# A change to a kernel

A Trainium2 kernel in raw Bass. Each change is traced through the code before it is run; then its result is given, and at the end why.

## The inputs

From the reference program:

~~~python
D_MODEL = 2048
BATCH = 1
SEQ = 1024
DEPTH = 2
CHUNK = 64
WINDOW = 128
WINDOW_CHUNKS = WINDOW // CHUNK
HEAD_DIM = 64
N_Q_HEADS = 16
N_KV_HEADS = 2
Q_PER_KV = N_Q_HEADS // N_KV_HEADS
D_ATTN = N_Q_HEADS * HEAD_DIM
D_KV = N_KV_HEADS * HEAD_DIM
D_RNN = 1024
N_RNN_BLOCKS = 16
RNN_BLOCK = D_RNN // N_RNN_BLOCKS
D_MIX = D_ATTN + D_RNN
D_IN = D_ATTN + 2 * D_KV + D_ATTN + D_RNN + D_RNN
CONV_WIDTH = 4
LRU_C = 8.0
ROPE_THETA = 10000.0
EPS = 1e-6
NEG_INF = -1e30
kernel_name = "hymba_swa_sink_rglru_hybrid"
_drawn_inputs = setup_inputs
def setup_inputs(seed: int = 0) -> dict:
    key = jax.random.key(seed)
    ks = jax.random.split(key, 16)
    f32 = jnp.float32
    x = jax.random.normal(ks[0], (BATCH, SEQ, D_MODEL), f32)
    norm_gain = 1.0 + 0.01 * jax.random.normal(ks[1], (DEPTH, D_MODEL), f32)
    w_in = jax.random.normal(ks[2], (DEPTH, D_MODEL, D_IN), f32) * D_MODEL ** -0.5
    conv_w = jax.random.normal(ks[3], (DEPTH, CONV_WIDTH, D_RNN), f32) * CONV_WIDTH ** -0.5
    conv_b = 0.01 * jax.random.normal(ks[4], (DEPTH, D_RNN), f32)
    w_rgate = jax.random.normal(ks[5], (DEPTH, N_RNN_BLOCKS, RNN_BLOCK, RNN_BLOCK), f32) * RNN_BLOCK ** -0.5
    b_rgate = 0.01 * jax.random.normal(ks[6], (DEPTH, D_RNN), f32)
    w_igate = jax.random.normal(ks[7], (DEPTH, N_RNN_BLOCKS, RNN_BLOCK, RNN_BLOCK), f32) * RNN_BLOCK ** -0.5
    b_igate = 0.01 * jax.random.normal(ks[8], (DEPTH, D_RNN), f32)
    a_c = jax.random.uniform(ks[9], (DEPTH, D_RNN), f32, minval=0.9, maxval=0.999)
    a0 = a_c ** (1.0 / LRU_C)
    lru_param = jnp.log(a0) - jnp.log1p(-a0)
    sinks = jax.random.normal(ks[10], (DEPTH, N_Q_HEADS), f32)
    w_out = jax.random.normal(ks[11], (DEPTH, D_MIX, D_MODEL), f32) * D_MIX ** -0.5
    final_gain = 1.0 + 0.01 * jax.random.normal(ks[12], (D_MODEL,), f32)
    return {"x": x, "norm_gain": norm_gain, "w_in": w_in, "conv_w": conv_w, "conv_b": conv_b,
            "w_rgate": w_rgate, "b_rgate": b_rgate, "w_igate": w_igate, "b_igate": b_igate,
            "lru_param": lru_param, "sinks": sinks, "w_out": w_out, "final_gain": final_gain}
def setup_inputs(seed=0):
    import zlib
    import numpy as np
    out = dict(_drawn_inputs(seed))
    spreads = {}
    factors = {'norm_gain': 8.0,
     'b_rgate': 8.0,
     'b_igate': 8.0,
     'sinks': 8.0,
     'final_gain': 33.621,
     'conv_b': 3.488}
    for name, (base, spread) in spreads.items():
        noise = np.random.default_rng([zlib.crc32(name.encode()), seed]).standard_normal(out[name].shape)
        drawn = base * np.exp(spread * noise) if base else spread * noise
        out[name] = __import__('jax').numpy.asarray(drawn.astype(out[name].dtype))
    for name, factor in factors.items():
        out[name] = (out[name] * factor).astype(out[name].dtype)
    return out
~~~

## The kernel

This version passes the check below. Parts that the changes do not touch are left out, as marked.

~~~python
from contextlib import ExitStack
import numpy as np
import concourse.bass as bass
from concourse import mybir
F32 = mybir.dt.float32
F32R = mybir.dt.float32r
ALU = mybir.AluOpType
ACT = mybir.ActivationFunctionType
AX_X = mybir.AxisListType.X
P = 128
DEPTH = 2
D = 2048
SEQ = 1024
TOK = 512
HALVES = SEQ // TOK
HD = 64
CH = 64
NCH = TOK // CH
KT = D // P
AT = 8
RT = 8
NKV = 2
TPK = AT // NKV
CW = 4
GW = 256
KU = 2
UPG = KT // KU
# ... lines 28 to 35 stand in the diff
STORES_A = ((0, 4), (4, 8), (8, 12), (12, 16))
# ... lines 37 to 39 left out
LAST = HALVES - 1
# ... lines 41 to 51 left out
STREAM = [(g, j) for j in range(5) for g in range(2)] + [(g, j) for g in range(2) for j in range(5, UPG)]
# ... lines 53 to 62 stand in the diff
LEAD = ((0, 0, 0, None), (1, 0, 1, 1), (3, 1, 1, 0), (2, 1, 0, 2))
LATE_OF = ((4, 0, 0, None), (5, 0, 1, None), (6, 1, 0, 3))
A11, S2, S3, S1, A12, S4, A22, A21 = range(8)
WHOLE = {A11: 0, A12: 1, A21: 2, A22: 3}
# ... lines 67 to 84 stand in the diff
    new = [("plain", *STREAM[s])] if s < 2 * UPG else beats_of(h, l, s // UPG)[s % UPG]
    BEAT[at] = list(range(len(UNIT), len(UNIT) + len(new)))
# ... lines 87 to 101 stand in the diff
def after(test):
    return 1 + max(n for n, unit in enumerate(UNIT) if test(*unit))
# ... lines 104 to 107 left out
LED = [(h, l, g) for h in range(HALVES) for l in range(DEPTH) for g in SEVEN[h, l]]
LED_AT = [[after(lambda *u: u == (h, l, "lead", g, b)) for h, l, g in LED] for b in range(4)]
# ... lines 110 to 118 stand in the diff
    return STREAM.index((GROUPS.index((what, t // 2)), UPG - 1)) + 1
SS = (12, 2)
# ... lines 121 to 127 stand in the diff
VAL = [v + 14 for v in VISIT[:NP]]
SB = 32
# ... lines 130 to 149 stand in the diff
XS = O0 + (OG - 1) * UPG + 1
GATES = [(what, 2 * g + m) for what, g in GROUPS if what in ("ga", "gr") for m in range(2)]
G0 = [slot_of(*gate) + 2 * (gate[1] % 2) for gate in GATES]
G1 = [max(G0[n] + 2, R0[t] + 14 if what == "gr" else VISIT[NP // 2 * (t // TPK + 1) + 1] + 4 + t % 2)
      for n, (what, t) in enumerate(GATES)]
# ... lines 155 to 157 left out
def build(nc, xt, w, blocks, gates, par, fgain, cossin, ident, out):
    with ExitStack() as ctx:
        def sb(name, shape, dt=F32):
            return ctx.enter_context(nc.sbuf_tensor(name, [P, *shape], dt))
        def over(name, at, shape, dt=F32R):
            return nc.alloc_sbuf_tensor_at(name, [P, *shape], dt, offset=at)
        def sem(name):
            return ctx.enter_context(nc.semaphore(name))
        operand = sb("operand", [KT, 2, TOK], F32R)
        x = sb("x", [KT, TOK])
        x_end = nc.sbuf_base
        mixed = sb("mixed", [KT, TOK])
# ... lines 170 to 177 stand in the diff
        tab = sb("tab", [2, TOK])
        xcut = sb("xcut", [2, TOK], F32R)
# ... lines 180 to 184 left out
        xr = sb("xr", [CW - 1 + TOK])
# ... lines 186 to 213 left out
        xsum = {zone: [over(f"xsum_{zone}{i}", t_at[zone][i], [2, 4, HT]) for i in range(NPAIR)] for zone in t_at}
        xraw = {zone: [over(f"xraw_{zone}{i}", t_at[zone][i] + (1 - HI_PART[zone][i]) * t_size // 2, [4, HT], F32)
# ... lines 216 to 221 stand in the diff
                q[:, 0, :, :, :].rearrange("p b t c -> p (b t c)")[:, 0:KB * HD].rearrange("p (n d) -> p n d", n=KB)]
        scaled_a = mixed[:, 0:KT // 2, :].rearrange("p k t -> p (k t)").rearrange("p (k t) -> p k t", k=KT)
        proj = [ctx.enter_context(nc.psum_tensor(f"proj{i}", [P, TOK], F32)) for i in range(4)]
# ... lines 225 to 231 left out
        w_in = [sem(f"w_in{i}") for i in range(RING)]
        gain_in = sem("gain_in")
        pars_in = sem("pars_in")
# ... lines 235 to 244 stand in the diff
        ss_done = sem("ss_done")
# ... lines 246 to 250 left out
        w_hi = sem("w_hi")
# ... lines 252 to 273 left out
        w_lo = sem("w_lo")
# ... lines 275 to 321 left out
        block = ctx.enter_context(nc.Block())
# ... lines 323 to 333 left out
        def at_t(h, l, zone, n):
            return NPAIR * ZONES.index((h, l, zone)) + n + 1
        def source(n):
# ... lines 337 to 342 stand in the diff
            return sums[SUMS[what], l, g].rearrange("r (q c) -> (r q) c", c=TOK)
        def batch_of(l, g):
            return next(n for n, (bl, first, size) in enumerate(BATCH) if bl == l and g - first in range(size))
        def bank_of(l, tile):
            return proj[2 * ((l * (PG + OG) + tile // 2) % 2) + tile % 2]
        def per_layer(h, l, count, n):
            return h * (DEPTH * count) + (l * count + n)
        def gate_buf(n):
            return mixed[:, KT - 2 + n, :] if n < 2 else gy[:, n % 2, :]
        def last_bank(half, m):
            return proj[2 * ((DEPTH * (PG + OG) - 1 + half) % 2) + m]
# ... lines 354 to 360 left out
        def _(sp_):
            def x_load(h, i):
                if i == 0:
                    for k in range(2):
# ... lines 365 to 407 stand in the diff
                                sp_.dma_start(out[h - 1, :, a:b, :], x[:, a:b, :]).then_inc(stored[a // 4], 16)
                        if s + 8 in R0:
                            j = R0.index(s + 8)
                            n = l * RT + j
                            sp_.wait_ge(gw_lo, h * (DEPTH * RT) + (n + 1))
                            sp_.dma_start(gw[:, n % GRING, :, :], gates[l, j]).then_inc(gw_in[n % GRING], 16)
                        if l == 1 and s == O0 + 12 and h == LAST:
                            sp_.wait_ge(v_done, per_layer(h, l, NP, NP))
                            sp_.dma_start(idn, ident).then_inc(idn_in, 16)
                        if l == 1 and s == O0 + 12 and h < LAST:
                            sp_.wait_ge(op_lo, at_op(h, 1, 1, KT - 1))
                            sp_.wait_ge(xsum_done, at_t(h, 1, "out", NPAIR - 1))
                            for i in range(KT // 4):
                                x_load(h + 1, i)
                        if l == 1 and s == O0 + (OG - 1) * UPG + 4 and h < LAST:
# ... lines 423 to 428 stand in the diff
            for a, b in STORES_F:
                sp_.wait_ge(fin_act, (b + 1) // 2)
                sp_.wait_ge(fin_dve, b // 2)
# ... lines 432 to 434 left out
            sp_.wait_ge(out_done_s, 16 * (len(STORES_A) + len(STORES_F)))
            for n in stored:
                sp_.wait_ge(n, 16 * LAST)
        @block.gpsimd
        def _(pool):
# ... lines 440 to 456 left out
            for n in range(len(BATCH) + 1):
# ... lines 458 to 477 left out
                if before:
                    pool.wait_ge(built[S4], 32 * n)
        @block.tensor
        def _(pe):
# ... lines 482 to 484 left out
            pe.sem_inc(s_done, 1)
# ... lines 486 to 493 stand in the diff
                if n == BEAT[h, l, 0][0]:
                    pe.wait_ge(evac, h * (DEPTH * TILES) + (l * TILES + 2))
                if g in SEVEN[h, l] and kind == "late" and j == 0:
# ... lines 497 to 522 stand in the diff
                zone = zone_of(g)
                what, m, half, t = (LEAD if kind == "lead" else LATE_OF)[j]
                if t is not None and g == next(i for i in SEVEN[h, l] if zone_of(i) == zone):
                    pe.wait_ge(xsum_lo, at_t(h, l, zone, NPAIR - 1))
                for i, pair in enumerate(JS[zone]):
                    for p, (a, b) in enumerate(((0, 0), (0, 1), (1, 0))):
# ... lines 529 to 534 left out
                        last = pe.matmul(bank_of(l, 2 * g + m)[:, HT * half:HT * half + HT],
                                         wcut[:, n % RING, a, P * i:P * i + P], src,
                                         start=(kind == "lead" and j % 2 == 0 and (i, p) == (0, 0)),
# ... lines 538 to 546 stand in the diff
                    k = KU * j + kk
# ... lines 548 to 554 stand in the diff
                if half == 0 or i < RING or i == UPG - 1:
                    last.then_inc(unit_done, 1)
# ... lines 557 to 559 left out
            def first_units():
                pe.wait_ge(evac, 4)
                for k in range(KU):
                    for s in range(2):
                        for a, b in ((0, 0), (0, 1), (1, 0)):
# ... lines 565 to 571 left out
                            for m in range(2):
                                c = k * GW + m * P
                                last = pe.matmul(proj[2 * s + m][:, :], wcut[:, s, a, c:c + P], operand[:, k, b, :],
# ... lines 575 to 610 left out
            def values(h, l, p):
                kv = 2 * p // NCH
                pe.wait_ge(pt_done, per_layer(h, l, NP, p + 1))
                if 2 * p % NCH == 0:
                    pe.wait_ge(vkey_dve, per_layer(h, l, 2 * WB, WB * (kv + 1)))
                    pe.wait_ge(vkey_act, per_layer(h, l, 2 * WB, WB * (kv + 1)))
                pe.wait_ge(exp_done, per_layer(h, l, 9 * NP, 9 * min(p + 2, NP)))
                if p > 0:
                    pe.wait_ge(attn_done, per_layer(h, l, 4 * NP, 4 * p))
                else:
                    pe.wait_ge(root_done, 3 * h + l + 1)
                gates_read = sum(r + 7 < VAL[p] for r in R0)
                if gates_read:
                    pe.wait_ge(i_done, per_layer(h, l, 2 * RT, 2 * gates_read))
                for b in range(WB):
                    for t in range(TPK):
                        for i in range(2):
                            rows = slice(SB * t, SB * t + SB)
                            c = (2 * p + i) % NCH
                            last = pe.matmul(ps_v[HD * i:HD * i + HD, t, :, :], vkey[kv][rows, 2 * c + b, :],
                                             probT[rows, :, i, :, SB * b:SB * b + SB], start=b == 0, stop=b == WB - 1)
                last.then_inc(v_done, 1)
# ... lines 633 to 674 left out
            def token_squares(part, src):
                for c in range(HT // P):
                    last = pe.matmul(ps_tok, src[:, HT + P * c:HT + P * c + P], pick[:, 1 - c:3 - c],
                                     start=(part, c) == (0, 0), stop=(part, c) == (2, 1))
                return last
            def fin_transposes(n):
# ... lines 681 to 693 left out
                for k in range(4):
                    t0 = HT + P * c
                    last = pe.transpose(fin_bank(n)[:, P * k:P * k + P], x[:, 4 * g + k, t0:t0 + P], idn[:, :])
# ... lines 697 to 707 left out
        @block.scalar
# ... lines 709 to 721 stand in the diff
                if zone == "out" and i >= 2:
                    act.wait_ge(op_lo, at_op(h, l, 1, AT + RT // 2 * (i - 1) - 1))
                act.activation(xsum[zone][i][:, HI_PART[zone][i], :, :], xraw[zone][i][:, :, :],
                               ACT.Copy).then_inc(xsum_hi, 1)
            def lead_copy_out(h, l, g):
                n = LED.index((h, l, g))
                act.wait_ge(unit_done, LED_AT[1][n])
# ... lines 729 to 823 left out
            def exponent(h, l, p, i):
# ... lines 825 to 830 left out
                for odd in range(2):
                    for pair in range(2):
                        act.activation(prob[:, odd, i, pair, :], ps_s[:, odd, i, pair, :], ACT.Exp, scale=HD ** -0.5,
                                       bias=stat[:, 1, odd, i, pair:pair + 1],
                                       accum_out=stat[:, 3, odd, i, pair:pair + 1]).then_inc(exp_done, 1)
# ... lines 836 to 842 stand in the diff
                        t0 = CH * (c + i)
                        act.activation(mixed[HD * odd:HD * odd + HD, TPK * kv:TPK * kv + TPK, t0:t0 + CH],
                                       ps_v[HD * i:HD * i + HD, :, odd, :], ACT.Copy).then_inc(attn_done, 1)
            def gate_weights_hi(h, l, j):
# ... lines 847 to 849 left out
                act.activation(gwcut[:, :, 0, :], gw[:, n % GRING, :, :], ACT.Copy).then_inc(gw_hi, 1)
# ... lines 851 to 900 left out
            for h in range(HALVES):
# ... lines 902 to 912 stand in the diff
# ... lines 913 to 928 left out
                        if h > 0 and l == 0 and s == SS_OUT - 1:
# ... lines 930 to 936 stand in the diff
                            if l == 0 and s == SQ_AT[k]:
                                square(h, 0, k)
# ... lines 939 to 945 stand in the diff
# ... lines 946 to 980 left out
# ... lines 981 to 987 stand in the diff
# ... lines 988 to 990 left out
                        for g in range(OG - 1):
                            late = LATE if g == OG - 2 and l == DEPTH - 1 and h == LAST else 0
# ... lines 993 to 998 left out
                        for g in SEVEN[h, l]:
# ... lines 1000 to 1008 stand in the diff
                if half == 0:
                    act.wait_ge(acc_done, at_acc(LAST, DEPTH * KT + k - 1))
# ... lines 1011 to 1014 left out
            weight_hi(TOTAL)
# ... lines 1016 to 1022 stand in the diff
# ... lines 1023 to 1030 left out
        def _(dve):
# ... lines 1032 to 1041 left out
            def mark(ins):
                ins.then_inc(step, 1)
# ... lines 1044 to 1051 stand in the diff
                pair = KU * JS[zone][i]
# ... lines 1053 to 1055 left out
                if zone == "in":
                    src = x if l == 1 else mixed
# ... lines 1058 to 1064 stand in the diff
                        for k in (pair, pair + 1):
                            dve.wait_ge(x_sem(k), 16 * (h + 1))
                        if h > 0:
                            dve.wait_ge(stored[T_ROOM[i]], 16 * h)
# ... lines 1069 to 1248 left out
            def conv(h, l, j):
                group_done(h, l, tile_of("xr", j))
                dve.wait_ge(conv_done, per_layer(h, l, RT, j))
                dve.tensor_copy(xr[:, 0:CW - 1], chist[:, l, j, :])
                dve.tensor_tensor(xr[:, CW - 1:], bank_of(l, tile_of("xr", j))[:, :], rstd[:, :], ALU.mult).then_inc(evac, 1)
                dve.wait_ge(evac, at_evac(h, l, tile_of("xr", j)))
                dve.tensor_copy(chist[:, l, j, :], xr[:, TOK:TOK + CW - 1])
# ... lines 1256 to 1283 left out
            def lru_m2(h, l, j):
                dve.wait_ge(a_done, per_layer(h, l, 3 * RT, 3 * j + 3))
# ... lines 1286 to 1292 stand in the diff
                                       ALU.mult, ALU.add).then_inc(scan_done, 1)
# ... lines 1294 to 1301 stand in the diff
                dve.wait_ge(abs_done, 1)
# ... lines 1303 to 1316 left out
                dve.tensor_scalar(sinks, sinks, HD ** 0.5, None, ALU.mult).then_inc(dve_set, 1)
# ... lines 1318 to 1324 stand in the diff
            x_lo(-1, DEPTH, 1)
# ... lines 1326 to 1330 left out
            for h in range(HALVES):
                for l in range(DEPTH):
                    for s in range(SLOTS):
# ... lines 1334 to 1339 left out
                        for g in range(OG - 1):
                            late = LATE if g == OG - 2 and l == DEPTH - 1 and h == LAST else 0
                            if s == O0 + UPG * (g + 1) + late:
# ... lines 1343 to 1353 stand in the diff
                                for n in range(NPAIR):
# ... lines 1355 to 1377 left out
                        if s - 4 in R0:
# ... lines 1379 to 1385 stand in the diff
                            for k in (KT - 2, KT - 1):
# ... lines 1387 to 1398 left out
                                scale_out(h - 1, k)
# ... lines 1400 to 1406 stand in the diff
# ... lines 1407 to 1431 left out
                                gated(h, l, n)
# ... lines 1433 to 1444 stand in the diff
                        for g in range(OG - 1):
                            late = LATE if g == OG - 2 and l == DEPTH - 1 and h == LAST else 0
                            if s == O0 + UPG * (g + 1) + 1 + late:
# ... lines 1448 to 1456 stand in the diff
                dve.tensor_tensor(x[:, t, part], last_bank(half, t % 2)[:, 0:HT], x[:, t, part],
                                  ALU.add).then_inc(fin_res, 1)
            def half_scale(i):
                dve.wait_ge(gained, LAST * KT + 2 * i + 2)
                to = rout[:, 0:HT].unsqueeze(1).to_broadcast([P, 2, HT])
                dve.tensor_tensor(scaled_a[:, 2 * i:2 * i + 2, :], x[:, 2 * i:2 * i + 2, 0:HT], to,
                                  ALU.mult).then_inc(half_out, 2)
# ... lines 1464 to 1473 left out
            dve.wait_ge(half_recip, 1)
# ... lines 1475 to 1484 stand in the diff
                half_scale(i)
# ... lines 1486 to 1516 left out
    xt = arr(x)[0].T.reshape(KT, P, HALVES, TOK).transpose(2, 1, 0, 3)
# ... lines 1518 to 1522 left out
    blocks = pairs.reshape(DEPTH, PG + OG, NPAIR, P, KU, 2, P).transpose(5, 4, 0, 1, 3, 2, 6)
    blocks = blocks.reshape(4, DEPTH, PG + OG, P // 4, 4 * TOK)
# ... lines 1525 to 1535 left out
    arrays = {"xt": xt, "w": w, "blocks": blocks, "gates": gates, "par": par, "fgain": tiles(final_gain),
              "cossin": rope_tables(), "ident": np.eye(P, dtype=np.float32)}
# ... lines 1538 to 1546 left out
    last = y[LAST].reshape(-1)
    first = last[:HT * D].reshape(P, KT, HT).transpose(2, 1, 0).reshape(HT, D)
    return np.ascontiguousarray(np.concatenate([early, first, last[HT * D:].reshape(HT, D)])[None])
~~~

## The check

Each version is built for the chip and then run in the instruction-level simulator with its race detector on. The run must end, and the outputs must be finite and agree with the reference within bounds. A version can fail by a data race, a semaphore race, a deadlock, NaN or inf, wrong values, a read of memory that it has not written, or a refusal by the build. The simulator fills memory that was never written with NaN and refuses most reads of bytes that still belong to an earlier tile.

## Change 1, to the kernel above

~~~diff
--- before.py
+++ after.py
@@ -28,8 +28,9 @@
 PG = 17
 OG = 8
 SLOTS = (PG + OG) * UPG
-RING = 4
-AHEAD = RING - 1
+RING = 6
+AHEAD = 3
+X_FIRST = 4
 HT = TOK // 2
 FIN = [(2 * i + m, c) for i in range(KT // 8) for c in range(HT // P) for m in range(2)]
 NF = len(FIN)
@@ -53,10 +54,9 @@
 STREAM += [(g, j) for g in range(2, PG + OG) for j in range(UPG)]
 X_EARLY = 8
 WARM = 9
-IN_FIRST = {(0, 0): 6, (0, 1): 4, (1, 0): 7, (1, 1): 4}
 IN_LAST = 15
-SEVEN = {(h, l): (*range(IN_FIRST[h, l], IN_LAST + 1),
-                  *range(PG + 2, PG + (7 if (h, l) == (LAST, DEPTH - 1) else 8)))
+IN_SEVEN = {(0, 0): (), (0, 1): (), (1, 0): range(7, IN_LAST + 1), (1, 1): range(7, IN_LAST + 1)}
+SEVEN = {(h, l): (*IN_SEVEN[h, l], *range(PG + 2, PG + (7 if (h, l) == (LAST, DEPTH - 1) else 8)))
          for h in range(HALVES) for l in range(DEPTH)}
 NPAIR = 4
 JS = {"in": (0, 1, 4, 5), "out": (0, 1, 2, 3)}
@@ -67,18 +67,30 @@
 SUMS = {S1: 0, S3: 1, S2: 2, S4: 3}
 def zone_of(g):
     return "in" if g < PG else "out"
+BUILT = [sorted({g for h in range(HALVES) for g in SEVEN[h, l]}) for l in range(DEPTH)]
+BLOCKS = (0, 2, 1, 3)
 def beats_of(h, l, g):
     mine, ahead = g in SEVEN[h, l], g + 1 in SEVEN[h, l]
-    p = [("plain", g, j) for j in range(UPG) if not mine or j not in JS[zone_of(g)]]
+    blocks = g in BUILT[l] and zone_of(g) == "in"
+    p = [("plain", g, j) for j in range(UPG) if not (mine or blocks) or j not in JS[zone_of(g)]]
     a = [("lead", g + 1, b) for b in range(4)]
     t = [("late", g, b) for b in range(3)]
+    if blocks and not mine:
+        p = [("block", g, b) for b in BLOCKS] + p
     if mine and ahead:
-        return [t[:2], p[:1], p[1:2], t[2:], a[:2], a[2:], p[2:3], p[3:]]
+        return [t[:2], p[:1], p[1:2], p[2:3], a[:2], a[2:], t[2:], p[3:]]
     if mine:
         return [t[:1], t[1:2], p[:1], t[2:], p[1:2], [], p[2:3], p[3:]]
     if ahead:
-        return [p[:1], p[1:2], p[2:3], [p[3], a[0]], [p[4], a[1]], [p[5], a[2]], a[3:], p[6:]]
+        return [p[:1], p[1:2], p[2:3], p[3:4], [p[4], a[0]], [p[5], a[1]], a[2:], p[6:]]
     return [[n] for n in p]
+def key_of(l, kind, g, j):
+    what = {"lead": LEAD, "late": LATE_OF}[kind][j][0] if kind in ("lead", "late") else None
+    if kind == "plain":
+        return ("plain", l, g, j)
+    if kind == "block":
+        return ("block", l, g, j)
+    return ("block", l, g, WHOLE[what]) if what in WHOLE else ("sum", l, g, SUMS[what])
 UNIT, BEAT, CUM = [], {}, {}
 for at in ((h, l, s) for h in range(HALVES) for l in range(DEPTH) for s in range(SLOTS)):
     h, l, s = at
@@ -87,15 +99,20 @@
     UNIT += [(h, l, *n) for n in new]
     CUM[at] = len(UNIT)
 TOTAL = len(UNIT)
-FIRST_PLAIN = {}
+FIRST_PLAIN, TOUCHED = {}, {}
 for n, (h, l, kind, g, j) in enumerate(UNIT):
     if kind == "plain":
         FIRST_PLAIN.setdefault((h, l, g), n)
+    TOUCHED.setdefault((h, l, g), n)
 def sums_at(h, l, g):
     return UPG * (g - 1) + (6 if g - 1 in SEVEN[h, l] else 7)
+def half_sum_at(h, l, g):
+    return UPG * (g - 1) + (5 if g - 1 in SEVEN[h, l] else 6)
 def tiles_read(kind, g, j):
     if kind == "plain":
         return {KU * j, KU * j + 1}
+    if kind == "block":
+        return {KU * i + j % 2 for i in JS[zone_of(g)]}
     if (kind, j) == ("lead", 0):
         return {KU * i for i in JS[zone_of(g)]}
     return {KU * i + 1 for i in JS[zone_of(g)]} if kind == "late" and j < 2 else set()
@@ -110,9 +127,22 @@
 ZONES = [(h, l, zone) for h in range(HALVES) for l in range(DEPTH) for zone in JS
          if any(zone_of(g) == zone for g in SEVEN[h, l])]
 TURNED = {at: after(lambda *u: u[:2] == at[:2] and zone_of(u[3]) == at[2] and u[2] != "plain") for at in ZONES}
-BUILT = [sorted({g for h in range(HALVES) for g in SEVEN[h, l]}) for l in range(DEPTH)]
 BATCH = [(l, g, 1 + (g + 1 in BUILT[l])) for l in range(DEPTH) for g in BUILT[l]
          if (g - max([0] + [n + 1 for n in range(g) if n not in BUILT[l]])) % 2 == 0]
+BATCH.sort(key=lambda batch: batch[1] < PG)
+KEYS = []
+CUT_AT = {}
+for n, (h, l, kind, g, j) in enumerate(UNIT):
+    if h == 0 and zone_of(g) == "in" and g in BUILT[l] and (kind, j) != ("block", WHOLE[A21]):
+        CUT_AT[key_of(l, kind, g, j)] = n
+        KEYS.append(key_of(l, kind, g, j))
+READY = {n for n, (h, l, *unit) in enumerate(UNIT) if h > 0 and key_of(l, *unit) in CUT_AT}
+STORED = sorted(CUT_AT.values())
+SPLIT = [n for n in range(TOTAL + UPG - RING) if n not in READY]
+SPLIT_NO = {n: i + 1 for i, n in enumerate(SPLIT)}
+X_BACK = [(0, 0), (1, 0), (1, 1)]
+def stores_through(n):
+    return sum(m % RING == n % RING for m in STORED if m <= n)
 def tile_of(what, t):
     return 2 * GROUPS.index((what, t // 2)) + t % 2
 def slot_of(what, t):
@@ -121,7 +151,7 @@
 SS_OUT = 3
 KV_EV = 13
 VT_TR = 18
-Q_AT = [2 * UPG + UPG * (t // 2) + 2 * (t % 2) for t in range(AT)]
+Q_AT = [2 * UPG + 4 * t for t in range(AT)]
 NB = NCH * NKV
 NP = NB // 2
 VISIT = [36 + UPG * p for p in range(NP + 2)]
@@ -130,20 +160,19 @@
 KB = (CH + TOK) // SB
 WB = P // SB
 V_AT = (20, VISIT[NP // 2 - 1] + 2)
-XR_EV = [slot_of("xr", j) + 2 * (j % 2) for j in range(RT)]
+XR_EV = [[slot_of("xr", j) + (6, 2)[h] * (j % 2) for j in range(RT)] for h in range(HALVES)]
 R0 = [slot_of("xr", j) + 8 * (j % 2) for j in range(RT)]
 MS = 129
 TAB_LD = 70
 T_AT = {(h, l, "out"): (126, 128, 136, 143) for h in range(HALVES) for l in range(DEPTH)}
-T_AT.update({(0, 0, "in"): (24, 26, 28, 30), (0, 1, "in"): (6, 7, 9, 11), (1, 0, "in"): (25, 33, 41, 49),
-             (1, 1, "in"): (6, 7, 9, 11)})
+T_AT.update({(1, 0, "in"): (25, 33, 41, 49), (1, 1, "in"): (6, 7, 9, 11)})
 T_ORDER = {(h, l, "out"): (0, 1, 2, 3) for h in range(HALVES) for l in range(DEPTH)}
 T_ORDER.update({(h, l, "in"): ((2, 0, 3, 1), (0, 1, 2, 3))[l] for h in range(HALVES) for l in range(DEPTH)})
 T_ROOM = (1, 3, 0, 2)
 HI_PART = {"in": (0, 0, 0, 1), "out": (0, 0, 0, 0)}
 SPILL = (1, 3, 0, 2)
 SPILL_AT = 1
-RELOAD = UPG * IN_LAST + 5
+RELOAD = UPG * IN_LAST + 7
 START_SUMS = 8
 XQ = 166
 LATE = 5
@@ -170,8 +199,8 @@
         mixed_end = nc.sbuf_base
         q = sb("q", [NKV, TOK // SB, TPK, SB])
         q_end = nc.sbuf_base
-        wraw = sb("wraw", [RING, KU * GW])
         wcut = sb("wcut", [RING, 2, KU * GW], F32R)
+        wall = over("wall", nc.sbuf_base - 4 * RING * 2 * KU * GW, [RING, 2, KU * GW], F32)
         kboth = sb("kboth", [NKV, CH + TOK])
         vfeat = sb("vfeat", [CH + TOK])
         vturn = sb("vturn", [CH + TOK])
@@ -216,6 +245,7 @@
                        for i in range(NPAIR)] for zone in t_at}
         sums = nc.dram_tensor("weight_sums", (4, DEPTH, PG + OG, P // 4, 4 * TOK), F32).ap()
         x_kept = nc.dram_tensor("x_kept", (4, P, KT // 4 * TOK), F32).ap()
+        cuts = nc.dram_tensor("weight_cuts", (len(KEYS), P, 2 * KU * GW), F32).ap()
         rout = mu
         rtok = sb("rtok", [HT // P])
         vkey = [mixed[:, TPK:TPK + 3, :].rearrange("p k t -> p (k t)")[:, 0:KB * HD].rearrange("p (n d) -> p n d", n=KB),
@@ -235,10 +265,11 @@
         par_in = sem("par_in")
         idn_in = sem("idn_in")
         x_in = [sem(f"x_in{i}") for i in range(KT // 2 + 1)]
-        xres_in = sem("xres_in")
+        xres_in = [sem(f"xres_in{i}") for i in range(KT // 2)]
         tab_in = sem("tab_in")
         gw_in = [sem(f"gw_in{i}") for i in range(GRING)]
         built = {n: sem(f"built{n}") for n in SUMS}
+        cut_out = [sem(f"cut_out{i}") for i in range(RING)]
         kept = [sem(f"kept{i}") for i in range(4)]
         stored = [sem(f"stored{i}") for i in range(4)]
         unit_done = sem("unit_done")
@@ -337,6 +368,8 @@
             h, l, kind, g, j = UNIT[n]
             if kind == "plain":
                 return w[l, g, j]
+            if kind == "block":
+                return blocks[j, l, g].rearrange("r (q c) -> (r q) c", c=TOK)
             what = (LEAD if kind == "lead" else LATE_OF)[j][0]
             if what in WHOLE:
                 return blocks[WHOLE[what], l, g].rearrange("r (q c) -> (r q) c", c=TOK)
@@ -365,43 +398,69 @@
                         sp_.dma_start(mixed[:, k, :], xt[h, :, k, :]).then_inc(x_sem(k), 16)
                 else:
                     sp_.dma_start(mixed[:, 2 * i:2 * i + 2, :], xt[h, :, 2 * i:2 * i + 2, :]).then_inc(x_in[i], 16)
+            def w_load(n):
+                at = n if n < TOTAL else n - UPG
+                h, l, kind, g, j = UNIT[at]
+                what = {"lead": LEAD, "late": LATE_OF}[kind][j][0] if kind in ("lead", "late") else None
+                if h == 0 and what in SUMS:
+                    sp_.wait_ge(built[what], 32 * (batch_of(l, g) + 1))
+                if n in READY:
+                    from_n = CUT_AT[key_of(l, kind, g, j)]
+                    sp_.wait_ge(cut_out[from_n % RING], 16 * stores_through(from_n))
+                    sp_.dma_start(wall[:, n % RING, :, :].rearrange("p a c -> p (a c)"),
+                                  cuts[KEYS.index(key_of(l, kind, g, j))]).then_inc(w_in[n % RING], 16)
+                    return
+                sp_.dma_start(wall[:, n % RING, 1, :], source(at)).then_inc(w_in[n % RING], 16)
             sp_.dma_start(mixed[:, 0, :], xt[0, :, 0, :]).then_inc(x_sem(0), 16)
-            sp_.dma_start(wraw[:, 0, :], source(0)).then_inc(w_in[0], 16)
-            sp_.dma_start(wraw[:, 1, :], source(1)).then_inc(w_in[1], 16)
+            w_load(0)
+            w_load(1)
             sp_.dma_start(mixed[:, 1, :], xt[0, :, 1, :]).then_inc(x_sem(1), 16)
-            sp_.dma_start(wraw[:, 2, :], source(2)).then_inc(w_in[2], 16)
+            w_load(2)
             x_load(0, 1)
-            sp_.dma_start(wraw[:, 3, :], source(3)).then_inc(w_in[3], 16)
+            w_load(3)
             x_load(0, 2)
+            w_load(4)
+            x_load(0, 3)
+            w_load(5)
+            for i in range(4, KT // 2):
+                x_load(0, i)
             for h in range(HALVES):
                 for l in range(DEPTH):
                     for s in range(SLOTS):
                         for u in BEAT[h, l, s]:
-                            next_u = u + RING if u + RING < TOTAL else u + RING - UPG
-                            kind, g, j = UNIT[next_u][2:]
-                            what = {"lead": LEAD, "late": LATE_OF}[kind][j][0] if kind != "plain" else None
-                            sp_.wait_ge(w_lo, u + 1)
-                            if h == 0 and what in SUMS:
-                                sp_.wait_ge(built[what], 32 * (batch_of(UNIT[next_u][1], g) + 1))
-                            sp_.dma_start(wraw[:, u % RING, :], source(next_u)).then_inc(w_in[u % RING], 16)
-                        if (h, l) == (0, 0) and s + 3 < KT // 2:
-                            x_load(0, s + 3)
+                            if u + RING < TOTAL:
+                                sp_.wait_ge(unit_done, u + 1)
+                                if u in STORED:
+                                    sp_.wait_ge(cut_out[u % RING], 16 * stores_through(u))
+                                w_load(u + RING)
+                            if u + 2 in STORED:
+                                sp_.wait_ge(w_lo, SPLIT_NO[u + 2])
+                                sp_.dma_start(cuts[KEYS.index(key_of(l, *UNIT[u + 2][2:]))],
+                                              wall[:, (u + 2) % RING, :, :].rearrange("p a c -> p (a c)")
+                                              ).then_inc(cut_out[(u + 2) % RING], 16)
                         if l == 0 and s in (4, TAB_LD):
                             sp_.wait_ge(q_done, per_layer(h, s // TAB_LD, AT, 1))
                             sp_.dma_start(tab[:, 0, :], cossin[0, h]).then_inc(tab_in, 16)
                             sp_.dma_start(tab[:, 1, :], cossin[1, h]).then_inc(tab_in, 16)
-                        if l == 1 and s - SPILL_AT in range(4):
+                        if (h, l, "in") in ZONES and l == 1 and s - SPILL_AT in range(4):
                             i = SPILL[s - SPILL_AT]
                             sp_.wait_ge(evac, at_evac(h, 0, tile_of("o", 4 * i + 3)))
                             sp_.dma_start(x_kept[i], x[:, 4 * i:4 * i + 4, :].rearrange("p k t -> p (k t)")
                                           ).then_inc(kept[i], 16)
-                        if s == RELOAD:
-                            sp_.wait_ge(unit_done, TURNED[h, l, "in"])
-                            if l == 0:
-                                sp_.dma_start(x[:, :, :], xt[h]).then_inc(xres_in, 16)
-                            else:
-                                sp_.dma_start(x[:, :, :].rearrange("p (i k) t -> p i (k t)", i=4),
-                                              x_kept.rearrange("i p c -> p i c")).then_inc(xres_in, 16)
+                        for i in range(KT // 2):
+                            if (h, l) in X_BACK and s == RELOAD + 2 * i:
+                                if (h, l, "in") in ZONES:
+                                    sp_.wait_ge(unit_done, TURNED[h, l, "in"])
+                                if l == 0:
+                                    if h > 0:
+                                        sp_.wait_ge(stored[i // 2], 16 * h)
+                                    sp_.dma_start(x[:, 2 * i:2 * i + 2, :], xt[h, :, 2 * i:2 * i + 2, :]
+                                                  ).then_inc(xres_in[i], 16)
+                                else:
+                                    sp_.wait_ge(kept[i // 2], 16 * sum(at < (h, l) for at in X_BACK if at[1] == 1) + 16)
+                                    half = i % 2 * 2 * TOK
+                                    sp_.dma_start(x[:, 2 * i:2 * i + 2, :].rearrange("p k t -> p (k t)"),
+                                                  x_kept[i // 2, :, half:half + 2 * TOK]).then_inc(xres_in[i], 16)
                         for a, b in STORES_W:
                             if h > 0 and l == 0 and s == NS + 2 * b:
                                 sp_.wait_ge(scaled, (h - 1) * KT + b)
@@ -423,6 +482,9 @@
                             sp_.wait_ge(unit_done, TURNED[h, 1, "out"])
                             for i in range(KT // 4, KT // 2):
                                 x_load(h + 1, i)
+            for n in range(TOTAL, TOTAL + UPG - RING):
+                sp_.wait_ge(unit_done, n + 1)
+                w_load(n)
             for a, b in STORES_A:
                 sp_.wait_ge(half_out, b)
                 sp_.dma_start(out_half[:, a:b, :], scaled_a[:, a:b, :]).then_inc(out_done_s, 16)
@@ -486,8 +548,8 @@
             pe.sem_inc(g_done, 2 * GRING)
             def next_bank(n):
                 h, l, kind, g, j = UNIT[n]
-                if n > 0 and UNIT[n - 1][:2] == (h, l) and j == 0 and (kind == "lead" or (kind == "plain" and
-                                                                                     g not in SEVEN[h, l])):
+                if n > 0 and UNIT[n - 1][:2] == (h, l) and j == 0 and n == TOUCHED[h, l, g] and (kind == "lead" or (kind in ("plain", "block")
+                                                                                     and g not in SEVEN[h, l])):
                     pe.wait_ge(evac, h * (DEPTH * TILES) + (l * TILES + 2 * g + 2))
             def unit(n):
                 h, l, kind, g, j = UNIT[n]
@@ -497,26 +559,31 @@
                     pe.wait_ge(lead_done, 3 * LED.index((h, l, g)) + 1)
                 if g in SEVEN[h, l] and kind == "plain" and n == FIRST_PLAIN[h, l, g]:
                     pe.wait_ge(lead_back, LED.index((h, l, g)) + 1)
-                pe.wait_ge(w_lo, n + 1)
-                if kind == "plain":
+                if n in READY:
+                    pe.wait_ge(w_in[n % RING], 16 * (n // RING + 1))
+                else:
+                    pe.wait_ge(w_lo, SPLIT_NO[n])
+                if kind in ("plain", "block"):
                     last = whole(n)
                 else:
                     last = halved(n)
                 last.then_inc(unit_done, 1)
             def whole(n):
                 h, l, kind, g, j = UNIT[n]
-                for kk in range(KU):
-                    k = KU * j + kk
-                    if g in (0, PG):
+                if kind == "plain":
+                    parts = [(KU * j + kk, m, kk * GW + m * P) for kk in range(KU) for m in range(2)]
+                else:
+                    parts = [(KU * pair + j % 2, j // 2, P * i) for i, pair in enumerate(JS[zone_of(g)])]
+                for k, m, c in parts:
+                    if g in (0, PG) and m == 0:
                         pe.wait_ge(op_lo, at_op(h, l, g // PG, k))
-                    for m in range(2):
-                        c = kk * GW + m * P
-                        for i, (a, b) in enumerate(((0, 0), (0, 1), (1, 0))):
-                            if (kk, m, i) == (KU - 1, 1, 2) and n + 1 < TOTAL:
-                                next_bank(n + 1)
-                            last = pe.matmul(bank_of(l, 2 * g + m)[:, :], wcut[:, n % RING, a, c:c + P],
-                                             operand[:, k, b, :], start=(k == 0 and i == 0),
-                                             stop=(k == KT - 1 and i == 2), skip_group_check=g in SEVEN[h, l])
+                    for i, (a, b) in enumerate(((0, 0), (0, 1), (1, 0))):
+                        if (k, m, c) == parts[-1] and i == 2 and n + 1 < TOTAL:
+                            next_bank(n + 1)
+                        last = pe.matmul(bank_of(l, 2 * g + m)[:, :], wcut[:, n % RING, a, c:c + P],
+                                         operand[:, k, b, :],
+                                         start=(i == 0 and k == 0),
+                                         stop=(k == KT - 1 and i == 2), skip_group_check=g in SEVEN[h, l])
                 return last
             def halved(n):
                 h, l, kind, g, j = UNIT[n]
@@ -538,9 +605,10 @@
                                          stop=(kind == "lead" and (i, p) == (NPAIR - 1, 2)), skip_group_check=True)
                 return last
             def half_unit(i, half, tiles=(0, 1)):
-                j = (i + RING * half) % UPG
+                j = (i + (UPG - RING) * half) % UPG
+                slot = (TOTAL + j - (UPG if half == 0 or j >= UPG - RING else 0)) % RING
                 if (half == 0 or i >= RING) and 0 in tiles:
-                    pe.wait_ge(w_lo, TOTAL - UPG + i + 1 + half * (UPG - RING))
+                    pe.wait_ge(w_lo, SPLIT_NO[TOTAL + i - (RING if half else UPG)])
                 elif i == 0:
                     pe.wait_ge(evac, at_evac(LAST, DEPTH - 1, TILES - 3))
                 for kk in range(KU):
@@ -548,7 +616,7 @@
                     for m in tiles:
                         c = kk * GW + m * P
                         for n, (a, b) in enumerate(((0, 0), (0, 1), (1, 0))):
-                            last = pe.matmul(last_bank(half, m)[:, 0:HT], wcut[:, (TOTAL + j) % RING, a, c:c + P],
+                            last = pe.matmul(last_bank(half, m)[:, 0:HT], wcut[:, slot, a, c:c + P],
                                              operand[:, k, b, HT * half:HT * half + HT],
                                              start=(i == 0 and kk == 0 and n == 0),
                                              stop=(i == UPG - 1 and kk == KU - 1 and n == 2))
@@ -709,13 +777,9 @@
         def _(act):
             def weight_hi(u):
                 act.wait_ge(w_in[u % RING], 16 * (u // RING + 1))
-                if u >= TOTAL:
-                    act.wait_ge(unit_done, u + 1)
-                elif u >= RING:
-                    act.wait_ge(unit_done, u - RING + 1)
                 if u == 1:
                     act.wait_ge(w_hi, 1)
-                act.activation(wcut[:, u % RING, 0, :], wraw[:, u % RING, :], ACT.Copy).then_inc(w_hi, 1)
+                act.activation(wcut[:, u % RING, 0, :], wall[:, u % RING, 1, :], ACT.Copy).then_inc(w_hi, 1)
             def xsum_cut_hi(h, l, zone, n):
                 i = T_ORDER[h, l, zone][n]
                 act.wait_ge(xsum_done, at_t(h, l, zone, n))
@@ -836,7 +900,7 @@
             def attn_out(h, l, p):
                 kv, c = 2 * p // NCH, 2 * p % NCH
                 act.wait_ge(v_done, per_layer(h, l, NP, p + 1))
-                if l == 0 and p == 0:
+                if l == 0 and p == 0 and (h, l, "in") in ZONES:
                     act.wait_ge(xsum_done, at_t(h, l, "in", NPAIR - 1))
                 for i in range(2):
                     for odd in range(2):
@@ -902,11 +966,11 @@
                 for l in range(DEPTH):
                     for s in range(SLOTS):
                         for u in BEAT[h, l, s][:1]:
-                            if u > 0 and u + AHEAD < TOTAL:
+                            if u > 0 and u + AHEAD < TOTAL and u + AHEAD not in READY:
                                 weight_hi(u + AHEAD)
-                                act.wait_ge(w_hi, u + AHEAD + 1)
+                                act.wait_ge(w_hi, SPLIT_NO[u + AHEAD])
                         for g in SEVEN[h, l]:
-                            if s == UPG * (g - 1) + 5:
+                            if s == half_sum_at(h, l, g):
                                 lead_copy_out(h, l, g)
                         for zone in JS:
                             if (h, l, zone) in ZONES:
@@ -930,7 +994,7 @@
                             squares_hi(h - 1, DEPTH)
                         if h > 0 and l == 0 and s == SS_OUT + 1:
                             root(h - 1, DEPTH)
-                        for k in range(X_EARLY if h else RING, KT):
+                        for k in range(X_EARLY if h else X_FIRST, KT):
                             if l == 0 and s == XH_AT[k]:
                                 x_hi(h, 0, k)
                         for k in range(X_EARLY if h else 0, KT):
@@ -939,7 +1003,8 @@
                         if l == 1 and s == 0:
                             for k in (KT - 2, KT - 1):
                                 square(h, 1, k)
-                            for k in (KT - 2, KT - 1):
+                        for k in range(X_EARLY, KT):
+                            if l == 1 and s == (k - X_EARLY) // 2:
                                 x_hi(h, 1, k)
                         if h == 0 and l == 0 and s == SS[0]:
                             act.wait_ge(par_in, 16)
@@ -981,7 +1046,7 @@
                         for k in range(KT):
                             if s == (MS + k // 2 if k < KT - 2 else MS + 10 + 2 * (k % 2)):
                                 mixed_hi(h, l, k)
-                            if s == XS + k // 2 and k < (KT - 2, X_EARLY)[l] and (l == 0 or h < LAST):
+                            if s == XS + k // 2 and k < X_EARLY and (l == 0 or h < LAST):
                                 x_hi(h, l + 1, k)
                             if l == 1 and h < LAST and k < X_EARLY and s == XQ + 2 * k:
                                 early_square(h, k)
@@ -1000,9 +1065,9 @@
                             if s == sums_at(h, l, g):
                                 lead_copy_back(h, l, g)
                         for u in BEAT[h, l, s][1:]:
-                            if u + AHEAD < TOTAL:
+                            if u + AHEAD < TOTAL and u + AHEAD not in READY:
                                 weight_hi(u + AHEAD)
-                                act.wait_ge(w_hi, u + AHEAD + 1)
+                                act.wait_ge(w_hi, SPLIT_NO[u + AHEAD])
             act.activation(eps[:, 1:2], eps[:, 0:1], ACT.Sqrt)
             def last_square(half, k):
                 act.wait_ge(fin_res, 2 * half + k % 2 + 1)
@@ -1016,7 +1081,7 @@
             act.wait_ge(half_ss, 1)
             act.wait_ge(scan_done, per_layer(LAST, DEPTH - 1, RT, RT))
             act.activation(rout[:, 0:HT], ps_half, ACT.Sqrt, scale=1.0 / D, bias=eps[:, 0:1]).then_inc(half_root, 1)
-            for i in range(1, RING):
+            for i in range(1, UPG - RING):
                 weight_hi(TOTAL + i)
             for k in (KT - 2, KT - 1):
                 last_square(1, k)
@@ -1044,8 +1109,8 @@
                 count[0] += 1
                 dve.wait_ge(step, 1 + count[0])
             def weight_lo(u):
-                dve.wait_ge(w_hi, u + 1)
-                dve.tensor_tensor(wcut[:, u % RING, 1, :], wraw[:, u % RING, :],
+                dve.wait_ge(w_hi, SPLIT_NO[u])
+                dve.tensor_tensor(wcut[:, u % RING, 1, :], wall[:, u % RING, 1, :],
                                   wcut[:, u % RING, 0, :].bitcast(F32), ALU.subtract).then_inc(w_lo, 1)
             def operand_sums(h, l, zone, n):
                 i = T_ORDER[h, l, zone][n]
@@ -1058,7 +1123,7 @@
                     first, second = src[:, pair, :], src[:, pair + 1, :]
                     g1, g2 = (pars[:, l, C_GAIN + k:C_GAIN + k + 1] for k in (pair, pair + 1))
                     if l == 1:
-                        dve.wait_ge(kept[T_ROOM[i]], 16 * (h + 1))
+                        dve.wait_ge(kept[T_ROOM[i]], 16 * sum(at <= (h, l) for at in X_BACK if at[1] == 1))
                         dve.wait_ge(op_lo, at_op(h, l, 0, KT - 1))
                         dve.wait_ge(acc_done, at_acc(h, KT * 2))
                     else:
@@ -1286,7 +1351,7 @@
                 dve.scalar_tensor_tensor(mu[:, :], r_in, 1.0, mu[:, :], ALU.add, ALU.mult).then_inc(m2_done, 1)
             def lru_scan(h, l, j):
                 dve.wait_ge(mult_done, per_layer(h, l, RT, j + 1))
-                if l == 0 and j == 0:
+                if l == 0 and j == 0 and (h, l, "in") in ZONES:
                     dve.wait_ge(xsum_done, at_t(h, l, "in", NPAIR - 1))
                 mark(dve.tensor_tensor(i_in[j % 2], i_in[j % 2], mu[:, :], ALU.mult))
                 dve.tensor_tensor_scan(mixed[:, AT + j, :], acc[:, :], i_in[j % 2], hlast[:, l, j:j + 1],
@@ -1294,8 +1359,8 @@
                 dve.wait_ge(scan_done, per_layer(h, l, RT, j + 1))
                 dve.tensor_copy(hlast[:, l, j:j + 1], mixed[:, AT + j, TOK - 1:TOK])
             def residual(h, l, t):
-                if t == 0:
-                    dve.wait_ge(xres_in, per_layer(h, l, 16, 16))
+                if t % 2 == 0 and (h, l) in X_BACK:
+                    dve.wait_ge(xres_in[t // 2], 16 * X_BACK.index((h, l)) + 16)
                 group_done(h, l, tile_of("o", t))
                 dve.tensor_tensor(x[:, t, :], bank_of(l, tile_of("o", t))[:, :], x[:, t, :], ALU.add).then_inc(evac, 1)
             def decay_table():
@@ -1318,7 +1383,7 @@
                 dve.tensor_scalar(biases, biases, 0.5, None, ALU.mult).then_inc(dve_set, 1)
                 dve.wait_ge(dve_set, 4)
             dve.wait_ge(w_in[0], 16)
-            dve.tensor_copy(wcut[:, 0, 0, :], wraw[:, 0, :]).then_inc(w_hi, 1)
+            dve.tensor_copy(wcut[:, 0, 0, :], wall[:, 0, 1, :]).then_inc(w_hi, 1)
             x_lo(-1, DEPTH, 0)
             weight_lo(0)
             weight_lo(1)
@@ -1343,11 +1408,11 @@
                                 residual(h, l, 2 * g)
                                 residual(h, l, 2 * g + 1)
                         for u in BEAT[h, l, s][:1]:
-                            if u > 0 and u + AHEAD < TOTAL:
+                            if u > 0 and u + AHEAD < TOTAL and u + AHEAD not in READY:
                                 weight_lo(u + AHEAD)
-                                dve.wait_ge(w_lo, u + AHEAD + 1)
+                                dve.wait_ge(w_lo, SPLIT_NO[u + AHEAD])
                         for g in SEVEN[h, l]:
-                            if s == UPG * (g - 1) + 5:
+                            if s == half_sum_at(h, l, g):
                                 lead_half_sum(h, l, g)
                         for zone in JS:
                             if (h, l, zone) in ZONES:
@@ -1379,7 +1444,7 @@
                             conv_lo(h, l, R0.index(s - 4))
                         if s - 3 in R0:
                             gate_weights_lo(h, l, R0.index(s - 3))
-                        for k in range(X_EARLY if h else RING, KT):
+                        for k in range(X_EARLY if h else X_FIRST, KT):
                             if l == 0 and s == XH_AT[k]:
                                 x_lo(h, 0, k)
                         if h > 0 and l == 0 and s == 1:
@@ -1400,7 +1465,8 @@
                         if l == 1 and s == 0:
                             for t in (KT - 2, KT - 1):
                                 add_square(h, 1, t)
-                            for k in (KT - 2, KT - 1):
+                        for k in range(X_EARLY, KT):
+                            if l == 1 and s == (k - X_EARLY) // 2:
                                 x_lo(h, 1, k)
                         if s == SS[l] - 1:
                             squares_lo(h, l)
@@ -1433,12 +1499,12 @@
                         for j in range(RT):
                             if s == R0[j] + 13:
                                 lru_scan(h, l, j)
-                        if s in XR_EV:
-                            conv(h, l, XR_EV.index(s))
+                        if s in XR_EV[h]:
+                            conv(h, l, XR_EV[h].index(s))
                         for k in range(KT):
                             if s == (MS + k // 2 if k < KT - 2 else MS + 10 + 2 * (k % 2)):
                                 mixed_lo(h, l, k)
-                            if s == XS + k // 2 and k < (KT - 2, X_EARLY)[l] and (l == 0 or h < LAST):
+                            if s == XS + k // 2 and k < X_EARLY and (l == 0 or h < LAST):
                                 x_lo(h, l + 1, k)
                             if l == 1 and h < LAST and 0 < k < X_EARLY and s == XQ + 2 * k:
                                 add_early_square(h, k)
@@ -1448,9 +1514,9 @@
                                 add_square(h, l + 1, 2 * g)
                                 add_square(h, l + 1, 2 * g + 1)
                         for u in BEAT[h, l, s][1:]:
-                            if u + AHEAD < TOTAL:
+                            if u + AHEAD < TOTAL and u + AHEAD not in READY:
                                 weight_lo(u + AHEAD)
-                                dve.wait_ge(w_lo, u + AHEAD + 1)
+                                dve.wait_ge(w_lo, SPLIT_NO[u + AHEAD])
             def last_residual(half, t):
                 dve.wait_ge(unit_done, TOTAL + half * (RING + 1 + t % 2))
                 part = slice(HT * half, HT * half + HT)
@@ -1475,10 +1541,7 @@
             weight_lo(TOTAL + 1)
             for i in range(2):
                 half_scale(i)
-            weight_lo(TOTAL + 2)
-            half_scale(2)
-            weight_lo(TOTAL + 3)
-            for i in range(3, KT // 2 - 3):
+            for i in range(2, KT // 2 - 3):
                 half_scale(i)
             last_residual(1, KT - 2)
             for i in range(KT // 2 - 3, KT // 2 - 1):
~~~

### Trace

1. The diff in order.
- Constants: RING 4 to 6, AHEAD stays 3, X_FIRST=4 replaces RING in the x_hi/x_lo ranges.
- SEVEN: no "in" groups for h=0, 7..15 for h=1. BUILT, "block" beats, key_of, TOUCHED, half_sum_at.
- KEYS, CUT_AT, READY, STORED, SPLIT, SPLIT_NO, X_BACK, BATCH sort; Q_AT, XR_EV, T_AT, RELOAD.
- SBUF: `wraw` goes, `wall` is an fp32 alias of `wcut`; DRAM `cuts`; semaphores `xres_in[8]`, `cut_out[6]`.
- SP: w_load, stores of cuts, spill and reload pieces, tail loads.
- PE: next_bank, waits in unit, whole for blocks, half_unit slots. ACT and DVE: split from wall, guards, x_hi/x_lo schedule, residual waits, tail.

2. Space. `wraw` was 4·512·4 = 8192 bytes per partition; `wcut` was 4·2·512·4 = 16384. Now `wcut` is 6·2·512·4 = 24576, so the total is unchanged. `wall` sits at `nc.sbuf_base - 4*RING*2*KU*GW` = base − 24576, which is `wcut` if the base stands directly after it. Semaphores grow by 7+6 = 13; the full count is in omitted lines.

3. Does splitting in place lose data? The raw load lands in part 1. ACT writes part 0 from `wall[:, u % RING, 1, :]`. DVE then writes part 1 = part 1 − part 0, elementwise at the same index, after `dve.wait_ge(w_hi, SPLIT_NO[u])`. Input and output coincide exactly, so each element is read before it is written. ACT's read is finished by the w_hi increment. Closed.

4. Slot reuse. The load for u+6 is issued after `unit_done >= u+1`, so PE has finished with slot u%6. If u is stored, it also waits `cut_out`. Weight_hi no longer waits unit_done, but w_in follows the load, which follows unit_done. For u=0..5 the loads are direct. Count: `16*(u//RING+1)`, loads of one slot being serial through unit_done. Closed.

5. Which units load by READY? Those with h=1, key in CUT_AT, 16 bytes per w_in as one DMA of 1024 floats. KEYS[i] has P × 2·KU·GW = 1024. Shape agrees. Only zone "in" and g in BUILT[l] = 7..15 plus out groups. CUT_AT therefore holds, for h=0, block units (b≠WHOLE[A21]=2, so 0,1,3) and plain ones at j=2,3,6,7. In h=1 lead: A11 (0), S3 (1), S2... LEAD items 0,0 is A11; (1)=S2, (3)=S1? The enumeration `A11, S2, S3, S1, A12, S4, A22, A21 = range(8)`: LEAD is A11,S2,S1,S3; LATE is A12,S4,A22. WHOLE keys A11, A12, A22 give 0,1,3: all stored; A21 is not used by Strassen-like units. The sums have key ("sum",...), never in CUT_AT since h=0 has none in "in". Consistent.

6. w_load and sums: `if h == 0 and what in SUMS: wait built`. In-zone sums are now first used at h=1 with no wait at the load. Who orders them? BATCH is sorted with out-zone first (False<True), so in batches come last. `built` increments 32 per batch. At h=0, out groups wait 32·(batch+1). For the h=1 in-group sums there is no wait printed. Is another in place? Pool's line `if before: pool.wait_ge(built[S4], 32 * n)` is only pool ordering. Before the diff in-groups were first used at h=0, where the wait stood; now the first read of in-zone sums is h=1, l=0, g=7. The SP queue's own waits on built at h=0 reach only out batches. The out groups: l=0 19..24, l=1 19..24 (25−1: PG+2=19 to PG+7=24 for h=0, range(19,25)). So at most the 3+3 (or so) out batches are waited.

7. Is it ordered by anything else? Batch filter for l: BUILT[l] = 7..15 and 19..24. For g=7: n not in BUILT below are 0..6, so base 7; 7,9,11,13,15 start, size 2,2,2,2,1. For out, base 19: 19,21,23. So batches: 3 + 3 out, then 5 + 5 in, 16 total. SP waits cover up to batch 6, built ≥ 192. In batches 6..15 write `sums[...]` by DMA on the pool queue, and SP's load `source(at)` reads `sums[SUMS[what], l, g]`. The pool loop runs `range(len(BATCH)+1)`, with lines 458–477 omitted.

8. Could another printed wait stand in? SP waits, among others, on unit_done, w_lo, cut_out, kept, stored, evac; none of its printed waits covers pool's built increments for all the in batches. PE does not wait on built in printed lines. A transitive edge could exist only in omitted code: pool may pace itself on others, but that orders pool after them, not SP after pool. One possibility: the omitted part may have an SP or other wait on built. The printed SP lines around the loads hold none, and the later `h == 0` test is explicit. The edge from pool's DRAM writes to SP's DRAM reads is therefore not in the printed code.

9. When does it matter? The first such read is w_load of lead 1 of g=7, h=1, l=0, issued six units early. In time the in batches may be long finished, since pool starts early and one half takes hundreds of units. Values would then be right, but completion by elapsed time orders nothing: the Trainium skill's DMA page says a DMA that reads what an earlier one wrote must wait on that DMA's completion semaphore.

10. Cut stores. Iteration u issues the store of u+2 after `w_lo >= SPLIT_NO[u+2]`. SPLIT_NO counts h=0 units consecutively, so it equals the DVE count. DVE's w_lo implies w_hi. The load of u+6 waits `16 * stores_through(u)`, with stores of one slot counted in order; each store was issued two iterations earlier. READY loads wait the same count for from_n. Closed.

11. Block arithmetic. Block order 0, 2, 1, 3: block 0 takes even k into m=0, block 2 even k into m=1, each starting at k=0, i=0. The later plain tiles end at k=15 with stop. next_bank fires for block 0 because `n == TOUCHED`; block 0 has j==0. Plain j=0 does not exist there. Closed.

12. Tail. UPG−RING = 2 extra units. In half 1, j=(i+2)%8; i=0..5 use slots TOTAL−6..TOTAL−1, i=6,7 use TOTAL, TOTAL+1. w_load(TOTAL) waits unit_done TOTAL+1, the first half-1 unit, which reads slot TOTAL−6, the slot being refilled. The increments for half 1 are 6, then one per i==7 call; last_residual waits TOTAL+7 and TOTAL+8. This agrees if tiles are split for the last two units, whose calls are omitted.

13. x return. X_BACK skips (0,1), where x is not overlaid because (0,1,"in") is not a zone. kept waits: `16*1` at (1,1) for DVE, and `16*0+16` for reload, one spill. xres_in[i] reaches 16, 32, 48 by index. RELOAD = 127, last piece at 141, before the first residual near 144. Closed.

14. Weighing. Slot reuse, in-place splitting, stored cuts and the tail close. The unclosed place is the second-half load of in-zone `sums`: the built wait is tied to h == 0 while those sums are now last in BATCH and first read at h=1. The forecast is an unordered DRAM write and read, reported by the race detector; the remaining doubt is an ordering in omitted lines.

Verdict before the run: it fails with a data race (chance of passing: 32 in 100).

### Result

The version read memory that it had not written, or went out of bounds.

~~~text
RuntimeError: Attempt to read data for sbuf tensor wall_49 (id: 11) accessed memory that's potentially conflicting with
  - wcut (line 190, 
~~~

## Why change 1 failed

Another version passed the same check. Against the failing version:

~~~diff
--- before.py
+++ after.py
@@ -402,12 +402,12 @@
                 at = n if n < TOTAL else n - UPG
                 h, l, kind, g, j = UNIT[at]
                 what = {"lead": LEAD, "late": LATE_OF}[kind][j][0] if kind in ("lead", "late") else None
-                if h == 0 and what in SUMS:
+                if what in SUMS:
                     sp_.wait_ge(built[what], 32 * (batch_of(l, g) + 1))
                 if n in READY:
                     from_n = CUT_AT[key_of(l, kind, g, j)]
                     sp_.wait_ge(cut_out[from_n % RING], 16 * stores_through(from_n))
-                    sp_.dma_start(wall[:, n % RING, :, :].rearrange("p a c -> p (a c)"),
+                    sp_.dma_start(wcut[:, n % RING, :, :].rearrange("p a c -> p (a c)").bitcast(F32),
                                   cuts[KEYS.index(key_of(l, kind, g, j))]).then_inc(w_in[n % RING], 16)
                     return
                 sp_.dma_start(wall[:, n % RING, 1, :], source(at)).then_inc(w_in[n % RING], 16)
@@ -436,7 +436,7 @@
                             if u + 2 in STORED:
                                 sp_.wait_ge(w_lo, SPLIT_NO[u + 2])
                                 sp_.dma_start(cuts[KEYS.index(key_of(l, *UNIT[u + 2][2:]))],
-                                              wall[:, (u + 2) % RING, :, :].rearrange("p a c -> p (a c)")
+                                              wcut[:, (u + 2) % RING, :, :].rearrange("p a c -> p (a c)").bitcast(F32)
                                               ).then_inc(cut_out[(u + 2) % RING], 16)
                         if l == 0 and s in (4, TAB_LD):
                             sp_.wait_ge(q_done, per_layer(h, s // TAB_LD, AT, 1))
~~~

The message reports a read through `wall` of bytes that belong to `wcut`. The message is cut off before it names the instruction, but the only read through `wall` that the repair changes is SP's cut store, `wall[:, (u + 2) % RING, :, :].rearrange("p a c -> p (a c)")`. It spans both parts of a slot. By then ACT has written part 0 and DVE part 1, both as `wcut`; `sp_.wait_ge(w_lo, SPLIT_NO[u + 2])` guarantees it. The first stored unit is 56 (h=0, l=0, g=7, block 0), slot 2, issued at u=54. The other printed reads of `wall`, in `weight_hi`, `weight_lo` and the first `dve.tensor_copy`, touch part 1 just after the load wrote it as `wall`.

The deciding rule comes from the check and the message: most reads of bytes are refused unless made under the name that last wrote them. The second hunk cures this by reading `wcut` with `.bitcast(F32)`. The first removes the mirror case, not run: a READY load written as `wall` and read by PE as `wcut`.

For this fault only the checker objects: `w_lo` orders the store, and the DMA page says a descriptor holds an address, so the same bytes move. The earlier kernel had no such overlap, since `wraw` was a separate buffer.

The trace in hindsight. Step 10 went wrong. It checked the store's semaphore counts and wrote "Closed" without asking under which name the bytes had been written. Step 1 had already called `wall` an alias, and step 3 had traced both parts. The printed `act.activation(wcut[:, u % RING, 0, :], ...)` and `dve.tensor_tensor(wcut[:, u % RING, 1, :], ...)` set beside the store's `wall[...]` showed the mismatch under the check's stated rule. Step 5 passed the reverse case, loads into `wall` that PE reads as `wcut`, on shape alone. Its "16 bytes per w_in" is a semaphore increment of 16, not a size. Step 2's growth of 13 semaphores leaves out `w_in`, which has `range(RING)` members and grows by 2, so the printed growth is 15. Step 14 repeated that the stored cuts close, and the verdict named a data race where the run was refused for a read of another tensor's bytes.

The second fault that steps 6 to 9 named looks real in the printed code: in-zone sums are first loaded at h=1 without a `built` wait. Its count of 6 out and 10 in batches holds. The passing version does not have it, since `if what in SUMS` now waits in both halves. The run stopped before that point, so the race itself was not run.

To carry over. Where a change lays a second name over a buffer, list for each read which name last wrote those exact bytes, as well as the semaphore that orders it. Where a load moves to a later loop half, check that its wait's condition still covers it.
